# A change to a kernel

A Trainium2 kernel in Tile. Each change is traced through the code before it is run; then its result is given, and at the end why.

## The inputs

From the reference program:

~~~python
D_MODEL = 2048
BATCH = 1
SEQ = 256
DEPTH = 1
SB_HEADS = 8
SB_HEAD_DIM = 128
SB_WIDTH = SB_HEADS * SB_HEAD_DIM
Q_BLOCK = 128
S5_WIDTH = 1024
S5_GROUP = 16
S5_GROUPS = S5_WIDTH // S5_GROUP
S5_STATE = 64
ML_HEADS = 4
ML_HEAD_DIM = 256
ML_WIDTH = ML_HEADS * ML_HEAD_DIM
ML_CHUNK = 64
ML_CONV = 4
N_GROUPS = 4
EXPERTS_PER_GROUP = 8
N_EXPERTS = N_GROUPS * EXPERTS_PER_GROUP
TOP_K = 2
EXPERT_FF = 256
EPS = 1e-6
IN_SIZES = (SB_WIDTH, SB_WIDTH, SB_WIDTH,
            S5_WIDTH,
            ML_WIDTH, ML_WIDTH, ML_WIDTH, ML_WIDTH,
            ML_HEADS, ML_HEADS,
            D_MODEL, D_MODEL, D_MODEL)
IN_COLS = sum(IN_SIZES)
kernel_name = "hybrid_sb_s5_mlstm_hmoe_adaln"
~~~

## The kernel

This version passes the check below. Parts that the changes do not touch are left out, as marked.

~~~python
import math
from contextlib import ExitStack
import numpy as np
import concourse.bass as bass
import concourse.tile as tile
from concourse import mybir
from concourse._compat import with_exitstack
F32 = mybir.dt.float32
F32R = mybir.dt.float32r
I32 = mybir.dt.int32
AF = mybir.ActivationFunctionType
ALU = mybir.AluOpType
AX = mybir.AxisListType
PSUM = bass.MemoryType.PSUM
P = 128
D = 2048
T = 256
W = 1024
NE = 32
FF = 256
# ... lines 21 to 36 left out
def kernel_body(ctx: ExitStack, tc: tile.TileContext, A, out, dbg=None):
# ... lines 38 to 41 left out
    cp = pool("cp", bufs=1)
    st = pool("st", bufs=3)
    ps = pool("ps", bufs=4, space=PSUM)
    def psum(tag, name):
        return ps.tile([P, 512], F32, tag=tag, name=name)
    cst = cp.tile([P, CONST_COLS], F32, name="cst")
    nc.gpsimd.dma_start(out=cst, in_=A["consts"])
    ident = cst[:, 0:128]
# ... lines 50 to 52 left out
    ones = cst[:, 512:640]
    iota = cst[:, 640:768]
# ... lines 55 to 57 left out
    iota4 = cst[:, 1298:1302]
# ... lines 59 to 69 left out
    gmoe = cp.tile([P, 4, 4], F32, name="gmoe")
# ... lines 71 to 74 left out
    def load_raw(src_ap, shape, name, rp=None, bufs=None):
        raw = (rp or st).tile([P, 2048], F32, tag="raw", bufs=bufs, name=name)
        n = 1
        for s in shape:
            n *= s
        names = "abc"[:len(shape)]
        v = raw[:, :n]
        if len(shape) > 1:
            kw = {names[i]: shape[i] for i in range(len(shape))}
            v = v.rearrange(f"p ({' '.join(names)}) -> p {' '.join(names)}", **kw)
        nc.sync.dma_start(out=v, in_=src_ap)
        return v
    def split(src, shape, name):
        hi = st.tile([P, 1024], F32R, tag="hi", name=name + "h")
        lo = st.tile([P, 1024], F32R, tag="lo", name=name + "l")
        names = "abc"[:len(shape)]
        kw = {names[i]: shape[i] for i in range(len(shape))}
        hv, lv = hi, lo
        if len(shape) > 1:
            pat = f"p ({' '.join(names)}) -> p {' '.join(names)}"
            hv, lv = hi.rearrange(pat, **kw), lo.rearrange(pat, **kw)
        nc.scalar.copy(out=hv, in_=src)
        nc.vector.tensor_tensor(out=lv, in0=src, in1=hv.bitcast(F32), op=ALU.subtract)
        return hv, lv
    def wsplit(src_ap, name):
        raw = load_raw(src_ap, (4, 512), name)
        parts = [split(raw[:, 2 * h:2 * h + 2, :], (2, 512), f"{name}_{h}") for h in range(2)]
        return lambda kk: (parts[kk // 2][0][:, kk % 2], parts[kk // 2][1][:, kk % 2])
    def mm3(o, lhs, rhs, start, stop, **kw):
        nc.tensor.matmul(o, lhsT=lhs[0], rhs=rhs[0], start=start, stop=False, **kw)
        nc.tensor.matmul(o, lhsT=lhs[0], rhs=rhs[1], start=False, stop=False, **kw)
        nc.tensor.matmul(o, lhsT=lhs[1], rhs=rhs[0], start=False, stop=stop, **kw)
# ... lines 107 to 154 left out
    def transpose(o, i, n):
        nc.tensor.transpose(o, i, ident[:n, :n])
    def scoped(name, **kw):
        es = ExitStack()
        return es, es.enter_context(tc.tile_pool(name=name, bufs=1, reuse_waits="tile", **kw))
    dr = pool("dr", bufs=1, space=bass.MemoryType.DRAM)
# ... lines 161 to 163 left out
    modc = cp.tile([P, 6, 16], F32, name="modc")
    G1 = cp.tile([P, 16], F32, name="G1")
    def ada_cols(v, acc, ncols, kcols):
        pt = psum("ms", f"adac{v}_{kcols}")
# ... lines 168 to 187 left out
    def ada_rest():
        for v in (2, 3, 4, 5):
            for half in range(2):
                acc = pbp.tile([P, 1024], F32, tag="acc", bufs=1, name=f"accr{v}_{half}")
                for jr in range(4):
                    for kp in range(2):
                        c0 = v * D + 1024 * half
                        raw = load_raw(A["w_ada"][512 * jr:512 * jr + 512, c0:c0 + 1024]
# ... lines 196 to 211 left out
        for tt in range(2):
            junk = st.tile([P, D], F32, tag="raw", name=f"junk{tt}")
            nc.scalar.activation(junk, x_sb[:, tt, :], AF.Square, accum_out=ss[:, tt:tt + 1])
        nc.scalar.activation(rstd, ss, AF.Sqrt, bias=eps_t, scale=1.0 / D)
        nc.vector.reciprocal(rstd, rstd)
        for tt in range(2):
            nc.vector.tensor_scalar(x_sb[:, tt, :], x_sb[:, tt, :], rstd[:, tt:tt + 1], None, op0=ALU.mult)
    def hT_block(j):
        sl = slice(4 * j, 4 * j + 4)
# ... lines 221 to 223 left out
        for kp in range(2):
            pt = psum("ms", f"xT{j}_{kp}").rearrange("p (k t) -> p k t", k=2)
            for q in range(2):
                kk = 2 * kp + q
# ... lines 228 to 230 left out
            for q in range(2):
                kk = 2 * kp + q
                k = 4 * j + kk
                nc.scalar.activation(h[:, kk, :], pt[:, q, :], AF.Identity, bias=modc[:, 0, k:k + 1],
                                     scale=G1[:, k:k + 1])
        nc.scalar.copy(out=hT[0][:, sl, :], in_=h)
# ... lines 237 to 239 left out
    def s5_params():
# ... lines 241 to 254 left out
        V = nc.vector
        xr, xi = t32(), t32()
        V.tensor_tensor(out=v2(xr), in0=v2(lre), in1=dtb, op=ALU.mult)
        V.tensor_tensor(out=v2(xi), in0=v2(lim), in1=dtb, op=ALU.mult)
# ... lines 259 to 276 left out
        V.tensor_tensor(out=cm1, in0=sh, in1=sh, op=ALU.mult)
# ... lines 278 to 284 left out
        V.tensor_tensor(out=em, in0=em, in1=xc, op=ALU.mult)
        V.tensor_tensor(out=mk, in0=xc, in1=xr, op=ALU.is_equal)
        V.tensor_scalar(em2, er, 1.0, None, op0=ALU.subtract)
        V.tensor_tensor(out=em, in0=em, in1=em2, op=ALU.subtract)
        V.tensor_tensor(out=em, in0=em, in1=mk, op=ALU.mult)
        V.tensor_tensor(out=em, in0=em, in1=em2, op=ALU.add)
        nr, ni, lr = t32(), t32(), t32()
        V.tensor_tensor(out=nr, in0=em, in1=cm1, op=ALU.mult)
        V.tensor_tensor(out=nr, in0=nr, in1=em, op=ALU.add)
        V.tensor_tensor(out=nr, in0=nr, in1=cm1, op=ALU.add)
        V.tensor_tensor(out=ni, in0=er, in1=sn, op=ALU.mult)
        V.tensor_scalar(lr, cm1, 1.0, None, op0=ALU.add)
        V.tensor_tensor(out=lr, in0=lr, in1=er, op=ALU.mult)
        dn, t1, cr, ci = t32(), t32(), t32(), t32()
        V.tensor_tensor(out=dn, in0=lre, in1=lre, op=ALU.mult)
        V.tensor_tensor(out=t1, in0=lim, in1=lim, op=ALU.mult)
        V.tensor_tensor(out=dn, in0=dn, in1=t1, op=ALU.add)
        V.reciprocal(dn, dn)
        V.tensor_tensor(out=cr, in0=nr, in1=lre, op=ALU.mult)
        V.tensor_tensor(out=t1, in0=ni, in1=lim, op=ALU.mult)
        V.tensor_tensor(out=cr, in0=cr, in1=t1, op=ALU.add)
        V.tensor_tensor(out=cr, in0=cr, in1=dn, op=ALU.mult)
        V.tensor_tensor(out=ci, in0=ni, in1=lre, op=ALU.mult)
        V.tensor_tensor(out=t1, in0=nr, in1=lim, op=ALU.mult)
        V.tensor_tensor(out=ci, in0=ci, in1=t1, op=ALU.subtract)
        V.tensor_tensor(out=ci, in0=ci, in1=dn, op=ALU.mult)
        pt = psum("ms", "s5c")
# ... lines 312 to 319 left out
        V.tensor_copy(out=LI, in_=pt[:, 32:64])
        V.tensor_scalar(LIn, pt[:, 32:64], -1.0, None, op0=ALU.mult)
        V.tensor_copy(out=cf, in_=pt[:, 64:128].rearrange("p (r j) -> p r j", r=2))
# ... lines 323 to 334 left out
        for r, (a0, a1, op) in enumerate(((0, 1, ALU.subtract), (1, 0, ALU.add))):
            V.tensor_tensor(out=ta, in0=br, in1=cb(a0), op=ALU.mult)
            V.tensor_tensor(out=tb, in0=bi, in1=cb(a1), op=ALU.mult)
            for g in range(2):
                sl = slice(64 * g, 64 * g + 64)
# ... lines 340 to 352 left out
        for r, nm in enumerate(("s5_c_re", "s5_c_im")):
# ... lines 354 to 367 left out
        pt = psum("ms", "stgT")
        transpose(pt[:, :72], stg, 72)
        tapd = cp.tile([P, 72], F32, name="tapd")
        V.tensor_copy(out=tapd, in_=pt[:, :72])
        s5["tap"] = tapd[:, :64].rearrange("p (w c) -> p w c", w=4)
        s5["d"] = tapd[:, 64:72]
    def ev_copy(dst, c0, scale=None):
# ... lines 375 to 400 left out
    def s5_run():
# ... lines 402 to 405 left out
        V = nc.vector
        for tb in range(T // TB):
# ... lines 408 to 410 left out
            for r in range(2):
                for u4 in range(2):
                    bank = [psum("ms", f"bub{tb}_{r}_{u4}_{q}").rearrange("p (u t) -> p u t", u=4)
                            for q in range(4)]
                    for uu in range(4):
                        ut = 4 * u4 + uu
                        for q in range(4):
                            sl = slice(32 * q, 32 * q + 32)
# ... lines 419 to 423 left out
            for t in range(TB):
                cur = bu[:, :, :, t]
# ... lines 426 to 440 left out
            for u4 in range(2):
                pt = psum("ms", f"yc{tb}_{u4}").rearrange("p (u t) -> p u t", u=4)
                for uu in range(4):
                    ut = 4 * u4 + uu
                    for q in range(4):
                        sl = slice(32 * q, 32 * q + 32)
# ... lines 447 to 457 left out
        nc.scalar.copy(out=ygs[0], in_=yg)
        V.tensor_tensor(out=ygs[1], in0=yg, in1=ygs[0].bitcast(F32), op=ALU.subtract)
# ... lines 460 to 473 left out
    def gates_chunk():
# ... lines 475 to 479 left out
        wh = p1.tile([P, 16, 8], F32R, name="wifh")
        wl = p1.tile([P, 16, 8], F32R, name="wifl")
        nc.scalar.copy(out=wh, in_=wif)
        nc.vector.tensor_tensor(out=wl, in0=wif, in1=wh.bitcast(F32), op=ALU.subtract)
        bias8 = cp.tile([8, 1], F32, name="bias8")
        nc.gpsimd.dma_start(out=bias8[0:4], in_=A["ml_i_bias"].rearrange("(p o) -> p o", o=1))
        nc.gpsimd.dma_start(out=bias8[4:8], in_=A["ml_f_bias"].rearrange("(p o) -> p o", o=1))
        pt = psum("ms", "gif")
        for k in range(16):
            mm3(pt[:8, :T], (wh[:, k, :], wl[:, k, :]), (hT[0][:, k, :], hT[1][:, k, :]), k == 0, k == 15)
# ... lines 490 to 496 stand in the diff
        nc.scalar.activation(e4, f4, AF.Abs)
        nc.scalar.activation(e4, e4, AF.Exp, scale=-1.0)
        nc.scalar.activation(e4, e4, AF.Ln, bias=ones[:4, 0:1])
        V.scalar_tensor_tensor(f4, f4, 0.0, e4, op0=ALU.min, op1=ALU.subtract)
        on4 = cp.tile([4, T], F32, name="on4")
        nc.gpsimd.memset(on4, 1.0)
        V.tensor_tensor_scan(e4, on4, f4, 0.0, op0=ALU.mult, op1=ALU.add)
        F4 = e4
        a4 = i4
        V.tensor_tensor(out=a4, in0=i4, in1=F4, op=ALU.subtract)
        M4 = p1.tile([4, T], F32, name="M4")
        V.tensor_tensor_scan(M4, on4, a4, 0.0, op0=ALU.mult, op1=ALU.max)
        em4 = F4
        V.tensor_tensor(out=em4, in0=F4, in1=M4, op=ALU.add)
        nc.scalar.activation(em4, em4, AF.Exp, scale=-1.0)
# ... lines 512 to 515 left out
        V.tensor_copy(out=acol, in_=pa[:, :8].rearrange("p (s h) -> p s h", s=2))
# ... lines 517 to 524 left out
        V = nc.vector
# ... lines 526 to 532 left out
        nc.scalar.activation(E, E, AF.Exp, scale=-1.0)
# ... lines 534 to 544 left out
    def mlstm_out(h, hh, S, v_sb, o_sb, rec4, yd):
        V = nc.vector
        pn = psum("ms", f"num{h}").rearrange("p (v t) -> p v t", v=2)
        for vt in range(2):
            c0 = 256 * hh + 128 * vt
            for s in range(2):
                o, t0, t1 = SEG[s]
                nc.tensor.matmul(pn[:, vt, t0:t1], lhsT=v_sb[:, s, c0:c0 + 128], rhs=S[:, o:o + t1 - t0],
                                 start=(s == 0), stop=(s == 1))
        pr = psum("ms", f"rb{h}")
        nc.tensor.matmul(pr[:, :T], lhsT=sel4[:, h, :], rhs=rec4, start=True, stop=True)
        y = p1.tile([P, 2, T], F32, tag="mly", name=f"mly{h}")
# ... lines 557 to 563 stand in the diff
        nc.scalar.activation(r4, den_ps[:4, :T], AF.Abs)
        V.tensor_tensor(out=r4, in0=r4, in1=ml["em4"], op=ALU.max)
        V.reciprocal(r4, r4)
        return r4
    def sb_head(h, hh, qt, kt, v_sb, yd):
        V = nc.vector
        pz = psum("ms", f"z{h}")
        for s in range(2):
            o, t0, t1 = SEG[s]
            nc.tensor.matmul(pz[:, o:o + t1 - t0], lhsT=kt[:, hh, 128 * s:128 * s + 128], rhs=qt[:, hh, t0:t1],
# ... lines 574 to 577 left out
        nc.scalar.activation(l, l, AF.Exp, scale=-1.0)
        nc.scalar.activation(l, l, AF.Ln, bias=ones[:, 0:1])
        sp = p1.tile([P, 384], F32, tag="sbs", bufs=2, name=f"sbs{h}")
        V.scalar_tensor_tensor(sp, z, 0.0, l, op0=ALU.max, op1=ALU.add)
        V.scalar_tensor_tensor(l, z, 0.0, l, op0=ALU.min, op1=ALU.subtract)
        for o in (0, 256):
            V.tensor_tensor(out=sp[:, o:o + 128], in0=sp[:, o:o + 128], in1=lt, op=ALU.mult)
        pr = psum("ms", f"rest{h}")
        nc.tensor.matmul(pr[:, 0:256], lhsT=gt, rhs=sp[:, 0:256], start=True, stop=False)
        nc.tensor.matmul(pr[:, 128:256], lhsT=ones, rhs=sp[:, 256:384], start=False, stop=True)
        nc.tensor.matmul(pr[:, 256:384], lhsT=gt, rhs=sp[:, 256:384], start=True, stop=True)
        V.tensor_tensor(out=l, in0=l, in1=pr[:, :384], op=ALU.subtract)
        nc.scalar.activation(l, l, AF.Exp)
        for o in (0, 256):
            V.tensor_tensor(out=l[:, o:o + 128], in0=l[:, o:o + 128], in1=lt, op=ALU.mult)
        py = psum("ms", f"sy{h}")
        for s in range(2):
            o, t0, t1 = SEG[s]
            nc.tensor.matmul(py[:, t0:t1], lhsT=v_sb[:, s, 128 * hh:128 * hh + 128], rhs=l[:, o:o + t1 - t0],
# ... lines 597 to 603 stand in the diff
    mlq0 = {}
    def qk_tile(nm, i):
        mlq0[nm, i] = p1.tile([P, 4, T], F32, tag=f"{nm[-1]}{i}", name=f"{nm}{i}")
        return mlq0[nm, i]
    early = [ChanChunk(f"u{i}", rows4(w_in, COL["u"] + 512 * i), 16, hT, "mm", ev_copy(u_sb, 4 * i))
# ... lines 609 to 618 left out
    for _ in s5g:
# ... lines 620 to 648 left out
        for nm, t in (("mlq", mq), ("mlk", mk)):
# ... lines 650 to 655 left out
        for hh in range(2):
# ... lines 657 to 660 left out
        for hh in range(2):
            mlstm_out(2 * i + hh, hh, SS[hh], mv, mo, rec4, ymld)
    for i in range(2):
        sq, sk = qk_tile("sbq", i), qk_tile("sbk", i)
        for nm, t, sc in (("sbq", sq, 128.0 ** -0.5), ("sbk", sk, None)):
# ... lines 666 to 668 left out
        for hh in range(4):
# ... lines 670 to 679 left out
    def yload(nm, yd):
        y = ytiles(nm)
        raw = load_raw(yd, (8, T), nm + "r")
        nc.scalar.copy(out=y[0], in_=raw)
# ... lines 684 to 687 left out
        for c4 in range(4):
# ... lines 689 to 711 left out
    for _ in s5r:
# ... lines 713 to 716 left out
        for c4 in range(2):
# ... lines 718 to 720 left out
    for _ in adag:
# ... lines 722 to 724 left out
    mh = [cp.tile([P, 16, T], F32R, tag=f"H{i}", name=f"mh{i}") for i in range(2)]
    for c4 in range(4):
        sl = slice(4 * c4, 4 * c4 + 4)
        nc.scalar.copy(out=mh[0][:, sl, :], in_=mT[:, sl, :])
        nc.vector.tensor_tensor(out=mh[1][:, sl, :], in0=mT[:, sl, :], in1=mh[0][:, sl, :].bitcast(F32),
                                op=ALU.subtract)
# ... lines 731 to 762 stand in the diff
        nc.scalar.activation(r, r, AF.Sqrt, bias=eps_t, scale=1.0 / D)
# ... lines 764 to 812 stand in the diff
        mx = sm([P, 2], nm + "mx")
        V.tensor_reduce(out=mx, in_=src, axis=AX.X, op=ALU.max)
        oh = sm([P, 2, n], nm + "oh")
        mn = sm([P, 2], nm + "mn")
        V.tensor_tensor(out=oh, in0=src, in1=mx[:, :, None].to_broadcast([P, 2, n]), op=ALU.is_equal)
        V.scalar_tensor_tensor(oh, oh, -100.0, iot[:, None, :].to_broadcast([P, 2, n]), op0=ALU.mult, op1=ALU.add)
        V.tensor_reduce(out=mn, in_=oh, axis=AX.X, op=ALU.min)
        V.tensor_tensor(out=oh, in0=oh, in1=mn[:, :, None].to_broadcast([P, 2, n]), op=ALU.is_equal)
        return mx, oh
    gm, oh = first_max(G, 4, iota4, "g")
    prk = psum("ms", "rank")
# ... lines 824 to 849 stand in the diff
    gw = sm([P, 2], "gw")
    V.tensor_reduce(out=gw, in_=ex, axis=AX.X, op=ALU.add)
    V.reciprocal(gw, gw)
    eg4 = sm([P, 2, 8, 4], "eg4")
    V.tensor_tensor(out=eg4, in0=E.rearrange("p t g e -> p t e g"),
                    in1=oh[:, :, None, :].to_broadcast([P, 2, 8, 4]), op=ALU.mult)
    eg = sm([P, 2, 8], "eg")
    V.tensor_reduce(out=eg, in_=eg4, axis=AX.X, op=ALU.add)
# ... lines 858 to 862 left out
    V.tensor_tensor(out=dd, in0=v2, in1=v1, op=ALU.subtract)
    nc.scalar.activation(dd, dd, AF.Exp)
    w1t = sm([P, 2], "w1t")
    V.tensor_scalar(w1t, dd, 1.0, None, op0=ALU.add)
    V.reciprocal(w1t, w1t)
    V.tensor_tensor(out=w1t, in0=w1t, in1=gw, op=ALU.mult)
    V.tensor_tensor(out=dd, in0=dd, in1=w1t, op=ALU.mult)
    V.tensor_tensor(out=oh1, in0=oh1, in1=w1t[:, :, None].to_broadcast([P, 2, 8]), op=ALU.mult)
# ... lines 871 to 917 stand in the diff
        parts = [split(raw[:, :, 2 * h:2 * h + 2, :].rearrange("p w k f -> p k w f"), (2, 2, 256),
                       f"w13_{e}_{j}_{h}") for h in range(2)]
# ... lines 920 to 934 stand in the diff
        pt = psum("ms", f"hT{e}")
        for f in range(2):
            transpose(pt[:, 128 * f:128 * f + 128], s1[:, 128 * f:128 * f + 128], P)
        hh = [pd.tile([P, 2, 128], F32R, tag=f"hh{i}", bufs=2, name=f"hh{i}_{e}") for i in range(2)]
# ... lines 939 to 1053 stand in the diff
    s5_log_dt=(64,), s5_b_re=(64, 64, 16), s5_b_im=(64, 64, 16), s5_c_re=(64, 16, 64), s5_c_im=(64, 16, 64),
    s5_d=(W,), s5_w_glu=(W, W), p_sb=(W, D), p_s5=(W, D), p_ml=(W, D), w_out=(D, D), moe_w_group=(D, 4),
    moe_b_group=(4,), moe_w_router=(D, 32), moe_b_router=(32,), moe_w1=(NE, D, FF), moe_w3=(NE, D, FF),
    moe_w2=(NE, FF, D))
def kernel(**inputs):
    import concourse.bacc as bacc
# ... lines 1060 to 1072 left out
~~~

## The check

Each version is built for the chip and then run in the instruction-level simulator with its race detector on. The run must end, and the outputs must be finite and agree with the reference within bounds. A version can fail by a data race, a semaphore race, a deadlock, NaN or inf, wrong values, a read of memory that it has not written, or a refusal by the build. The simulator fills memory that was never written with NaN and refuses most reads of bytes that still belong to an earlier tile. Tile gives a tile its slot at its first write; tiles of one tag take their slots in the order in which the code first writes them, while other ready work may be reordered; a deadlock over slots is found when the kernel is built.

## Change 1, to the kernel above

~~~diff
--- before.py
+++ after.py
@@ -490,7 +490,7 @@
         g8 = p1.tile([8, T], F32, name="g8")
         nc.scalar.activation(g8, pt[:8, :T], AF.Identity, bias=bias8)
         f4 = p1.tile([4, T], F32, tag="f4", name="f4")
-        nc.sync.dma_start(out=f4, in_=g8[4:8, :])
+        nc.gpsimd.dma_start(out=f4, in_=g8[4:8, :])
         i4 = g8[0:4, :]
         V = nc.vector
         e4 = p1.tile([4, T], F32, name="e4")
@@ -557,7 +557,7 @@
         for vt in range(2):
             V.tensor_tensor(out=y[:, vt, :], in0=o_sb[:, 2 * hh + vt, :], in1=pr[:, :T], op=ALU.mult)
         V.tensor_tensor(out=y, in0=y, in1=pn, op=ALU.mult)
-        nc.sync.dma_start(out=yd[:, 2 * h:2 * h + 2, :], in_=y)
+        nc.gpsimd.dma_start(out=yd[:, 2 * h:2 * h + 2, :], in_=y)
     def mlstm_rec(den_ps):
         V = nc.vector
         r4 = p1.tile([4, T], F32, tag="f4", name="r4")
@@ -597,7 +597,7 @@
                              start=(s == 0), stop=(s == 1))
         y = p1.tile([P, T], F32, tag="sby", bufs=2, name=f"sby{h}")
         nc.scalar.copy(out=y, in_=py[:, :T])
-        nc.sync.dma_start(out=yd[:, h, :], in_=y)
+        nc.gpsimd.dma_start(out=yd[:, h, :], in_=y)
     w_in = A["w_in"]
     u_sb = pbp.tile([P, 8, T], F32, tag="u", name="u_sb")
     s5g = s5_params()
@@ -731,32 +731,66 @@
     p2s.close()
     pu.close()
     pb.close()
+    V = nc.vector
     pd = pool("pd", bufs=1, reuse_waits="tile")
     x1 = pd.tile([P, 2, D], F32, name="x1")
     nc.sync.dma_start(out=x1, in_=A["x"].rearrange("(t p) d -> p t d", p=P))
-    def bcast_rows(v, dst):
-        for j in range(4):
-            dg = pd.tile([P, 128, 4], F32, tag="dg", name=f"dg{v}{j}")
-            nc.vector.tensor_tensor(out=dg, in0=ident[:, :, None].to_broadcast([P, 128, 4]),
-                                    in1=modc[:, v, None, 4 * j:4 * j + 4].to_broadcast([P, 128, 4]), op=ALU.mult)
-            pt = psum("ms", f"bc{v}{j}")
-            nc.tensor.matmul(pt, lhsT=ones, rhs=dg.rearrange("p q k -> p (q k)"), start=True, stop=True)
-            nc.scalar.copy(out=dst[:, 512 * j:512 * j + 512], in_=pt)
-    gb = pd.tile([P, D], F32, tag="gb", name="g1b")
-    bcast_rows(2, gb)
+    grow = dr.tile([2, D], F32, name="grow")
+    def gate_row(i, v):
+        nc.gpsimd.dma_start(out=grow[i].rearrange("(j q k) -> q j k", q=P, k=4),
+                            in_=modc[:, v, :].rearrange("p (j k) -> p j k", k=4))
+        dst = pd.tile([P, D], F32, tag="gb", name=f"gb{v}")
+        nc.gpsimd.dma_start(out=dst, in_=grow[i].rearrange("(o c) -> o c", o=1).to_broadcast([P, D]))
+        return dst
+    gb1 = gate_row(0, 2)
+    wr = pd.tile([P, 16, 36], F32, name="wr")
+    for nm, n, o in (("moe_w_group", 4, 0), ("moe_w_router", 32, 4)):
+        wt = pd.tile([P, 4, 4 * n], F32, tag="jk", bufs=2, name=f"{nm}_t")
+        nc.gpsimd.dma_start(out=wt, in_=A[nm].rearrange("(j p k) c -> p j (k c)", p=P, k=4))
+        nc.gpsimd.tensor_copy(out=wr[:, :, o:o + n], in_=wt.rearrange("p j (k c) -> p (j k) c", k=4))
+    rb = pd.tile([1, 36], F32, name="rb")
+    nc.gpsimd.dma_start(out=rb[:, 0:4], in_=A["moe_b_group"].rearrange("(o c) -> o c", o=1))
+    nc.gpsimd.dma_start(out=rb[:, 4:36], in_=A["moe_b_router"].rearrange("(o c) -> o c", o=1))
+    G2 = cp.tile([P, 16], F32, name="G2")
+    V.scalar_tensor_tensor(G2, modc[:, 4, :], 1.0, gmoe.rearrange("p j k -> p (j k)"), op0=ALU.add, op1=ALU.mult)
+    wg = pd.tile([P, 16, 36], F32, name="wg")
+    V.tensor_tensor(out=wg, in0=wr, in1=G2[:, :, None].to_broadcast([P, 16, 36]), op=ALU.mult)
     ssp = cp.tile([P, 2, 4], F32, name="ssp")
-    jk = pd.tile([P, 512], F32, tag="jk", bufs=2, name="jk0")
+    L2 = pd.tile([P, 36], F32, name="L2")
+    def shift_logits():
+        pt = psum("ms", "l2r")
+        for k in range(16):
+            nc.tensor.matmul(pt[:1, :36], lhsT=modc[:, 3, k:k + 1], rhs=wr[:, k, :], start=(k == 0), stop=(k == 15))
+        row = pd.tile([1, 36], F32, name="l2row")
+        V.tensor_tensor(out=row, in0=pt[:1, :36], in1=rb, op=ALU.add)
+        pt = psum("ms", "l2b")
+        nc.tensor.matmul(pt[:, :36], lhsT=ones[0:1, :], rhs=row, start=True, stop=True)
+        V.tensor_copy(out=L2, in_=pt[:, :36])
+    lps = {}
     def ev_out(c4):
         def f(tt, b):
             sl = slice(512 * c4, 512 * c4 + 512)
             tmp = pd.tile([P, 512], F32, tag="jk", bufs=2, name=f"ot{c4}{tt}")
-            nc.vector.tensor_tensor(out=tmp, in0=b, in1=gb[:, sl], op=ALU.mult)
-            nc.vector.tensor_tensor(out=x1[:, tt, sl], in0=x1[:, tt, sl], in1=tmp, op=ALU.add)
-            nc.scalar.activation(tmp, x1[:, tt, sl], AF.Square, accum_out=ssp[:, tt, c4:c4 + 1])
+            V.tensor_tensor(out=tmp, in0=b, in1=gb1[:, sl], op=ALU.mult)
+            V.tensor_tensor(out=x1[:, tt, sl], in0=x1[:, tt, sl], in1=tmp, op=ALU.add)
+            sq = pd.tile([P, 512], F32, tag="sq", name=f"sq1_{c4}{tt}")
+            nc.scalar.activation(sq, x1[:, tt, sl], AF.Square, accum_out=ssp[:, tt, c4:c4 + 1])
+            if c4 == 0 and tt == 0:
+                lps["b"] = psum("ms", "logits")
+            pt = psum("ms", f"x1T{c4}{tt}").rearrange("p (k t) -> p k t", k=4)
+            for kk in range(4):
+                transpose(pt[:, kk, :], x1[:, tt, 512 * c4 + kk:512 * c4 + 512:4], P)
+            xt = pd.tile([P, 4, 128], F32, tag="x1T", bufs=2, name=f"x1Ts{c4}{tt}")
+            V.tensor_copy(out=xt, in_=pt)
+            for kk in range(4):
+                nc.tensor.matmul(lps["b"][:, 36 * tt:36 * tt + 36], lhsT=xt[:, kk, :], rhs=wg[:, 4 * c4 + kk, :],
+                                 start=(c4 == 0 and kk == 0 and tt == 0), stop=(c4 == 3 and kk == 3),
+                                 skip_group_check=True)
+            if c4 == 0 and tt == 1:
+                shift_logits()
         return f
     for c4 in range(4):
         TokChunk(f"wo{c4}", rows_kp(A["w_out"], 512 * c4), 16, mh, "mm", ev_out(c4)).run()
-    V = nc.vector
     def rstd_of(ssparts, nm):
         r = cp.tile([P, 2], F32, name=nm)
         V.tensor_reduce(out=r, in_=ssparts, axis=AX.X, op=ALU.add)
@@ -764,49 +798,13 @@
         V.reciprocal(r, r)
         return r
     r2 = rstd_of(ssp, "r2")
-    G2 = cp.tile([P, 16], F32, name="G2")
-    V.scalar_tensor_tensor(G2, modc[:, 4, :], 1.0, gmoe.rearrange("p j k -> p (j k)"), op0=ALU.add, op1=ALU.mult)
-    xnt = [pd.tile([P, D], F32, tag="XG1", bufs=3, name=f"xn2_{i}") for i in range(2)]
-    xs = [cp.tile([P, 2, D], F32R, tag=f"H{i}", name=f"xs{i}") for i in range(2)]
-    for tt in range(2):
-        V.tensor_scalar(xnt[tt], x1[:, tt, :], r2[:, tt:tt + 1], None, op0=ALU.mult)
-    h2t = [pd.tile([P, 8, T], F32, tag="XG0", bufs=3, name=f"h2T{i}") for i in range(2)]
-    for j in range(4):
-        for kp in range(2):
-            pt = psum("ms", f"h2p{j}{kp}").rearrange("p (k t) -> p k t", k=2)
-            for q in range(2):
-                kk = 2 * kp + q
-                for tt in range(2):
-                    transpose(pt[:, q, tt * 128:tt * 128 + 128], xnt[tt][:, 512 * j + kk:512 * j + 512:4], P)
-            for q in range(2):
-                k = 4 * j + 2 * kp + q
-                if q == 0:
-                    nc.scalar.activation(h2t[k // 8][:, k % 8, :], pt[:, q, :], AF.Identity, bias=modc[:, 3, k:k + 1],
-                                         scale=G2[:, k:k + 1])
-                else:
-                    V.tensor_scalar(h2t[k // 8][:, k % 8, :], pt[:, q, :], G2[:, k:k + 1], modc[:, 3, k:k + 1], op0=ALU.mult,
-                                    op1=ALU.add)
-    wr = pd.tile([P, 16, 36], F32, name="wr")
-    for nm, n, o in (("moe_w_group", 4, 0), ("moe_w_router", 32, 4)):
-        wt = pd.tile([P, 4, 4 * n], F32, tag="jk", bufs=2, name=f"{nm}_t")
-        nc.gpsimd.dma_start(out=wt, in_=A[nm].rearrange("(j p k) c -> p j (k c)", p=P, k=4))
-        nc.gpsimd.tensor_copy(out=wr[:, :, o:o + n], in_=wt.rearrange("p j (k c) -> p (j k) c", k=4))
-    rb = pd.tile([P, 36], F32, name="rb")
-    nc.gpsimd.dma_start(out=rb[:, 0:4], in_=A["moe_b_group"].rearrange("(o c) -> o c", o=1).to_broadcast([P, 4]))
-    nc.gpsimd.dma_start(out=rb[:, 4:36], in_=A["moe_b_router"].rearrange("(o c) -> o c", o=1).to_broadcast([P, 32]))
-    pl = psum("ms", "logits")
-    for tt in range(2):
-        for k in range(16):
-            nc.tensor.matmul(pl[:, 36 * tt:36 * tt + 36], lhsT=h2t[k // 8][:, k % 8, 128 * tt:128 * tt + 128], rhs=wr[:, k, :],
-                             start=(k == 0), stop=(k == 15))
-    for tt in range(2):
-        nc.scalar.copy(out=xs[0][:, tt, :], in_=xnt[tt])
-        V.tensor_tensor(out=xs[1][:, tt, :], in0=xnt[tt], in1=xs[0][:, tt, :].bitcast(F32), op=ALU.subtract)
+    gb2 = gate_row(1, 5)
     def sm(shape, nm):
         return pd.tile(shape, F32, name=nm)
     lg = sm([P, 2, 36], "lg")
-    V.tensor_tensor(out=lg, in0=pl[:, :72].rearrange("p (t c) -> p t c", t=2),
-                    in1=rb[:, None, :].to_broadcast([P, 2, 36]), op=ALU.add)
+    for tt in range(2):
+        V.scalar_tensor_tensor(lg[:, tt, :], lps["b"][:, 36 * tt:36 * tt + 36], r2[:, tt:tt + 1], L2, op0=ALU.mult,
+                               op1=ALU.add)
     G = lg[:, :, 0:4]
     E = lg[:, :, 4:36].rearrange("p t (g e) -> p t g e", g=4)
     def first_max(src, n, iot, nm):
@@ -824,26 +822,50 @@
     nc.tensor.matmul(prk[:, 0:4], lhsT=lt, rhs=oh[:, 0, :], start=True, stop=True)
     nc.tensor.matmul(prk[:, 4:8], lhsT=ones, rhs=oh[:, 0, :], start=True, stop=False)
     nc.tensor.matmul(prk[:, 4:8], lhsT=lt, rhs=oh[:, 1, :], start=False, stop=True)
+    xs = [cp.tile([P, 2, D], F32R, tag=f"H{i}", name=f"xs{i}") for i in range(2)]
+    def xs_piece(tt, c):
+        sl = slice(1024 * c, 1024 * c + 1024)
+        nc.scalar.activation(xs[0][:, tt, sl], x1[:, tt, sl], AF.Copy, scale=r2[:, tt:tt + 1])
+        V.scalar_tensor_tensor(xs[1][:, tt, sl], x1[:, tt, sl], r2[:, tt:tt + 1], xs[0][:, tt, sl].bitcast(F32),
+                               op0=ALU.mult, op1=ALU.subtract)
+    xs_piece(0, 0)
     rk4 = sm([P, 2, 4], "rk4")
     V.tensor_tensor(out=rk4, in0=prk[:, :8].rearrange("p (t g) -> p t g", t=2), in1=oh, op=ALU.mult)
     rank = sm([P, 2], "rank_t")
     V.tensor_reduce(out=rank, in_=rk4, axis=AX.X, op=ALU.add)
     sel = pd.tile([P, 2, 4, 128], F32R, name="sel")
-    for tt in range(2):
-        for g in range(4):
+    def sel_group(g):
+        for tt in range(2):
             V.tensor_scalar(sel[:, tt, g, :], iota, rank[:, tt:tt + 1], oh[:, tt, g:g + 1], op0=ALU.is_equal,
                             op1=ALU.mult)
-    cnt_ps = psum("ms", "cnt")
-    for tt in range(2):
-        nc.tensor.matmul(cnt_ps[:1, 0:4], lhsT=ones[:, 0:1], rhs=oh[:, tt, :], start=(tt == 0), stop=(tt == 1))
-    big = pd.tile([1, 4], F32, name="big")
-    cnt2 = pd.tile([1, 2], F32, name="cnt2")
-    V.tensor_reduce(out=cnt2[:, 0:1], in_=cnt_ps[:1, 0:4], axis=AX.X, op=ALU.max)
-    V.tensor_scalar(big, cnt_ps[:1, 0:4], 128.5, 8.0, op0=ALU.is_ge, op1=ALU.mult)
-    V.tensor_tensor(out=big, in0=big, in1=iota4[:1], op=ALU.mult)
-    V.tensor_reduce(out=cnt2[:, 1:2], in_=big, axis=AX.X, op=ALU.max)
-    cnti = pd.tile([1, 2], I32, name="cnti")
-    V.tensor_copy(out=cnti, in_=cnt2)
+    sel_group(0)
+    xs_piece(1, 0)
+    xs_piece(0, 1)
+    xs_piece(1, 1)
+    def gather(g):
+        XG = [pd.tile([P, 16, P], F32R, tag=f"XG{i}", bufs=2, name=f"XG{i}_{g}") for i in range(2)]
+        for j in range(4):
+            pt = psum("ms", f"xg{g}{j}").rearrange("p (k s) -> p k s", k=4)
+            for kk in range(4):
+                for i in range(2):
+                    for tt in range(2):
+                        nc.tensor.matmul(pt[:, kk, :], lhsT=xs[i][:, tt, 512 * j + kk:512 * j + 512:4],
+                                         rhs=sel[:, tt, g, :], start=(i == 0 and tt == 0),
+                                         stop=(i == 1 and tt == 1))
+            h = pd.tile([P, 4, P], F32, tag="x1T", bufs=2, name=f"hg{g}{j}")
+            for kk in range(4):
+                k = 4 * j + kk
+                if kk % 2 == 0:
+                    nc.scalar.activation(h[:, kk, :], pt[:, kk, :], AF.Identity, bias=modc[:, 3, k:k + 1],
+                                         scale=G2[:, k:k + 1])
+                else:
+                    V.tensor_scalar(h[:, kk, :], pt[:, kk, :], G2[:, k:k + 1], modc[:, 3, k:k + 1], op0=ALU.mult,
+                                    op1=ALU.add)
+            xh, xl = (XG[i][:, 4 * j:4 * j + 4, :] for i in range(2))
+            nc.scalar.copy(out=xh, in_=h)
+            V.tensor_tensor(out=xl, in0=h, in1=xh.bitcast(F32), op=ALU.subtract)
+        return XG
+    XG = gather(0)
     ex = sm([P, 2, 4], "ex")
     V.tensor_tensor(out=ex, in0=G, in1=gm[:, :, None].to_broadcast([P, 2, 4]), op=ALU.subtract)
     nc.scalar.activation(ex, ex, AF.Exp)
@@ -871,47 +893,41 @@
     V.tensor_tensor(out=oh2, in0=oh2, in1=dd[:, :, None].to_broadcast([P, 2, 8]), op=ALU.mult)
     within = sm([P, 2, 8], "within")
     V.tensor_tensor(out=within, in0=oh1, in1=oh2, op=ALU.add)
-    selT = pd.tile([P, 4, T], F32R, name="selT")
     gg = pd.tile([P, 4, 8], F32, name="gg")
-    pg = psum("ms", "gg")
-    for g in range(4):
+    def slot_gates(g):
+        pg = psum("ms", f"gg{g}")
         for tt in range(2):
-            nc.tensor.matmul(pg[:, 8 * g:8 * g + 8], lhsT=sel[:, tt, g, :].bitcast(F32), rhs=within[:, tt, :],
+            nc.tensor.matmul(pg[:, :8], lhsT=sel[:, tt, g, :].bitcast(F32), rhs=within[:, tt, :],
                              start=(tt == 0), stop=(tt == 1))
-    V.tensor_copy(out=gg, in_=pg[:, :32].rearrange("p (g e) -> p g e", g=4))
-    for g2 in range(2):
-        pt = psum("ms", f"selT{g2}").rearrange("p (g t) -> p g t", g=2)
-        for gi in range(2):
-            for tt in range(2):
-                transpose(pt[:, gi, 128 * tt:128 * tt + 128], sel[:, tt, 2 * g2 + gi, :].bitcast(F32), P)
-        nc.scalar.copy(out=selT[:, 2 * g2:2 * g2 + 2, :], in_=pt)
-    def gather(pr):
-        XG = [[None, None], [None, None]]
-        for j in range(4):
-            if j % 2 == 0:
-                for i in range(2):
-                    XG[i][j // 2] = pd.tile([P, 8, T], F32R, tag=f"XG{i}", bufs=3, name=f"XG{i}_{pr}_{j}")
-            for kp in range(2):
-                pt = psum("ms", f"xg{pr}{j}{kp}").rearrange("p (k s) -> p k s", k=2)
-                for q in range(2):
-                    kk = 2 * kp + q
-                    for i in range(2):
-                        for tt in range(2):
-                            nc.tensor.matmul(pt[:, q, :], lhsT=xs[i][:, tt, 512 * j + kk:512 * j + 512:4],
-                                             rhs=sel[:, tt, 2 * pr:2 * pr + 2, :].rearrange("p g s -> p (g s)"),
-                                             start=(i == 0 and tt == 0), stop=(i == 1 and tt == 1))
-                h = pd.tile([P, 2, T], F32, tag="hg", bufs=2, name=f"hg{pr}{j}{kp}")
-                k0 = 4 * j + 2 * kp
-                for q in range(2):
-                    k = k0 + q
-                    nc.scalar.activation(h[:, q, :], pt[:, q, :], AF.Identity, bias=modc[:, 3, k:k + 1],
-                                         scale=G2[:, k:k + 1])
-                xh, xl = (XG[i][k0 // 8][:, k0 % 8:k0 % 8 + 2, :] for i in range(2))
-                nc.scalar.copy(out=xh, in_=h)
-                V.tensor_tensor(out=xl, in0=h, in1=xh.bitcast(F32), op=ALU.subtract)
-        return XG
+        V.tensor_copy(out=gg[:, g, :], in_=pg[:, :8])
+    def sel_T(g):
+        pt = psum("ms", f"selT{g}")
+        for tt in range(2):
+            transpose(pt[:, 128 * tt:128 * tt + 128], sel[:, tt, g, :].bitcast(F32), P)
+        o = pd.tile([P, T], F32R, tag="selT", bufs=2, name=f"selTs{g}")
+        nc.scalar.copy(out=o, in_=pt[:, :T])
+        return o
+    slot_gates(0)
+    for g in range(1, 4):
+        sel_group(g)
+    cnt_ps = psum("ms", "cnt")
+    for tt in range(2):
+        nc.tensor.matmul(cnt_ps[:1, 0:4], lhsT=ones[:, 0:1], rhs=oh[:, tt, :], start=(tt == 0), stop=(tt == 1))
+    big = pd.tile([1, 4], F32, name="big")
+    cnt2 = pd.tile([1, 2], F32, name="cnt2")
+    V.tensor_reduce(out=cnt2[:, 0:1], in_=cnt_ps[:1, 0:4], axis=AX.X, op=ALU.max)
+    V.tensor_scalar(big, cnt_ps[:1, 0:4], 128.5, 8.0, op0=ALU.is_ge, op1=ALU.mult)
+    V.tensor_tensor(out=big, in0=big, in1=iota4[:1], op=ALU.mult)
+    V.tensor_reduce(out=cnt2[:, 1:2], in_=big, axis=AX.X, op=ALU.max)
+    cnti = pd.tile([1, 2], I32, name="cnti")
+    V.tensor_copy(out=cnti, in_=cnt2)
+    nraw = [0]
+    def moe_raw(name):
+        nraw[0] += 1
+        rp = st if nraw[0] % 5 in (0, 2, 4) else pd
+        return rp.tile([P, 2048], F32, tag="raw", bufs=3 if rp is st else 2, name=name)
     def moe_w13(e, j):
-        raw = st.tile([P, 2048], F32, tag="raw", name=f"w13_{e}_{j}").rearrange("p (w k f) -> p w k f", w=2, k=4)
+        raw = moe_raw(f"w13_{e}_{j}").rearrange("p (w k f) -> p w k f", w=2, k=4)
         for wi, nm in enumerate(("moe_w1", "moe_w3")):
             nc.sync.dma_start(out=raw[:, wi], in_=A[nm][e, 512 * j:512 * j + 512, :]
                               .rearrange("(p k) f -> p k f", k=4))
@@ -920,15 +936,14 @@
         def get(kk):
             return tuple(parts[kk // 2][i][:, kk % 2].rearrange("p w f -> p (w f)") for i in range(2))
         return get
-    def expert(e, XG, gi, py):
+    def expert_in(e, XG):
         g, el = divmod(e, 8)
         ph = psum("ms", f"h{e}")
         for j in range(4):
             w = moe_w13(e, j)
             for kk in range(4):
                 k = 4 * j + kk
-                sl = slice(128 * gi, 128 * gi + 128)
-                mm3(ph, (XG[0][k // 8][:, k % 8, sl], XG[1][k // 8][:, k % 8, sl]), w(kk), k == 0, k == 15)
+                mm3(ph, (XG[0][:, k, :], XG[1][:, k, :]), w(kk), k == 0, k == 15)
         s1 = pd.tile([P, FF], F32, tag="s1", bufs=2, name=f"s1_{e}")
         nc.scalar.activation(s1, ph[:, :FF], AF.Silu)
         V.scalar_tensor_tensor(s1, ph[:, FF:], gg[:, g, el:el + 1], s1, op0=ALU.mult, op1=ALU.mult)
@@ -939,115 +954,153 @@
         pv = pt[:, :256].rearrange("p (f s) -> p f s", f=2)
         nc.scalar.copy(out=hh[0], in_=pv)
         V.tensor_tensor(out=hh[1], in0=pv, in1=hh[0].bitcast(F32), op=ALU.subtract)
+        return hh
+    def expert_out(e, hh, py):
+        el = e % 8
+        w = []
         for f in range(2):
-            raw = load_raw(A["moe_w2"][e, 128 * f:128 * f + 128, :], (2048,), f"w2_{e}_{f}")
+            raw = moe_raw(f"w2_{e}_{f}")
+            nc.sync.dma_start(out=raw, in_=A["moe_w2"][e, 128 * f:128 * f + 128, :])
+            w.append(raw)
+        for f in range(2):
             for half in range(2):
-                wh, wl = split(raw[:, 1024 * half:1024 * half + 1024], (1024,), f"w2s_{e}_{f}_{half}")
+                wh, wl = split(w[f][:, 1024 * half:1024 * half + 1024], (1024,), f"w2s_{e}_{f}_{half}")
                 for c in range(2):
                     sl = slice(512 * c, 512 * c + 512)
                     mm3(py[2 * half + c], (hh[0][:, f], hh[1][:, f]), (wh[:, sl], wl[:, sl]),
                         el == 0 and f == 0, el == 7 and f == 1)
-    gb2 = pd.tile([P, D], F32, tag="gb", name="g2b")
-    bcast_rows(5, gb2)
-    ss2 = cp.tile([P, 2, 4], F32, name="ss2")
-    def combine(lhs, rhs, nm):
+    def last_out(e, hh, py):
+        w = []
+        for half in range(2):
+            raw = moe_raw(f"w2_{e}_{half}").rearrange("p (f c) -> p f c", f=2)
+            nc.sync.dma_start(out=raw, in_=A["moe_w2"][e, :, 1024 * half:1024 * half + 1024]
+                              .rearrange("(f p) c -> p f c", p=P))
+            w.append(raw)
+        for c in range(4):
+            sl = slice(512 * (c % 2), 512 * (c % 2) + 512)
+            wh, wl = split(w[c // 2][:, :, sl], (2, 512), f"w2s_{e}_{c}")
+            for f in range(2):
+                mm3(py[c], (hh[0][:, f], hh[1][:, f]), (wh[:, f], wl[:, f]), False, f == 1)
+    def evac(yh, g, py, c):
+        sl = slice(512 * c, 512 * c + 512)
+        t = pd.tile([P, 512], F32, tag="jk", bufs=2, name=f"yt{g}_{c}")
+        V.tensor_tensor(out=t, in0=py[c], in1=gb2[:, sl], op=ALU.mult)
+        nc.scalar.copy(out=yh[0][:, sl], in_=t)
+        V.tensor_tensor(out=yh[1][:, sl], in0=t, in1=yh[0][:, sl].bitcast(F32), op=ALU.subtract)
+    def combine(lhs, rhs, nm, c, after=None):
+        sl = slice(512 * c, 512 * c + 512)
         for tt in range(2):
+            pt = psum("ms", f"sc{nm}{tt}{c}")
+            for i, r in enumerate(rhs):
+                nc.tensor.matmul(pt, lhsT=lhs[:, 128 * tt:128 * tt + 128], rhs=r[:, sl],
+                                 start=(i == 0), stop=(i == len(rhs) - 1))
+            V.tensor_tensor(out=x1[:, tt, sl], in0=x1[:, tt, sl], in1=pt, op=ALU.add)
+            if after is not None:
+                after(c, tt, sl)
+    def overflow():
+        load = dict(min_val=0, skip_runtime_bounds_check_because="counted in the kernel")
+        _, (nmax,) = nc.values_load_multi_w_load_instructions(cnti[0:1, 0:1], max_val=T, **load)
+        with tc.If(nmax > 128):
+            _, (e0,) = nc.values_load_multi_w_load_instructions(cnti[0:1, 1:2], engines=[mybir.EngineType.SP],
+                                                                max_val=24, **load)
+            rk2 = pd.tile([P, 2], F32, name="rk2")
+            V.tensor_scalar(rk2, rank, 128.0, None, op0=ALU.subtract)
+            so = pd.tile([P, 2, 128], F32R, tag="x1T", bufs=2, name="so")
+            for tt in range(2):
+                V.tensor_scalar(so[:, tt, :], iota, rk2[:, tt:tt + 1], None, op0=ALU.is_equal)
+            soT = pd.tile([P, T], F32, tag="x1T", bufs=2, name="soT")
+            pt = psum("ms", "soTp")
+            for tt in range(2):
+                transpose(pt[:, 128 * tt:128 * tt + 128], so[:, tt, :].bitcast(F32), P)
+            nc.scalar.copy(out=soT, in_=pt[:, :T])
+            go = pd.tile([P, 8], F32, name="go")
+            pt = psum("ms", "gop")
+            for tt in range(2):
+                nc.tensor.matmul(pt[:, :8], lhsT=so[:, tt, :].bitcast(F32), rhs=within[:, tt, :], start=(tt == 0),
+                                 stop=(tt == 1))
+            V.tensor_copy(out=go, in_=pt[:, :8])
+            xo = pd.tile([P, 16, P], F32, tag="XG0", bufs=2, name="xo")
+            for k in range(16):
+                c0 = 512 * (k // 4) + k % 4
+                pt = psum("ms", f"xo{k}")
+                for i in range(2):
+                    for tt in range(2):
+                        nc.tensor.matmul(pt[:, :128], lhsT=xs[i][:, tt, c0:c0 + 509:4], rhs=so[:, tt, :],
+                                         start=(i == 0 and tt == 0), stop=(i == 1 and tt == 1))
+                nc.scalar.activation(xo[:, k, :], pt[:, :128], AF.Identity, bias=modc[:, 3, k:k + 1],
+                                     scale=G2[:, k:k + 1])
+            py2 = [psum("mm", f"yo{c}") for c in range(4)]
+            for el in range(8):
+                ph = psum("ms", f"ho{el}")
+                for j in range(4):
+                    raw = st.tile([P, 2048], F32, tag="raw", name=f"o13_{el}_{j}")
+                    rv = raw.rearrange("p (w k f) -> p w k f", w=2, k=4)
+                    for wi, nm in enumerate(("moe_w1", "moe_w3")):
+                        nc.sync.dma_start(out=rv[:, wi], in_=A[nm][bass.ds(e0 + el, 1), 512 * j:512 * j + 512, :]
+                                          .rearrange("o (p k) f -> p (o k) f", k=4))
+                    for kk in range(4):
+                        k = 4 * j + kk
+                        nc.tensor.matmul(ph, lhsT=xo[:, k, :], rhs=rv[:, :, kk, :], start=(k == 0), stop=(k == 15))
+                s1 = pd.tile([P, FF], F32, tag="s1", bufs=2, name=f"so1_{el}")
+                nc.scalar.activation(s1, ph[:, :FF], AF.Silu)
+                V.scalar_tensor_tensor(s1, ph[:, FF:], go[:, el:el + 1], s1, op0=ALU.mult, op1=ALU.mult)
+                pt = psum("ms", f"hoT{el}")
+                for f in range(2):
+                    transpose(pt[:, 128 * f:128 * f + 128], s1[:, 128 * f:128 * f + 128], P)
+                ho = pd.tile([P, 2, P], F32, tag="hh0", bufs=2, name=f"ho_{el}")
+                nc.scalar.copy(out=ho, in_=pt[:, :T].rearrange("p (f s) -> p f s", f=2))
+                for f in range(2):
+                    raw = st.tile([P, 2048], F32, tag="raw", name=f"o2_{el}_{f}")
+                    nc.sync.dma_start(out=raw, in_=A["moe_w2"][bass.ds(e0 + el, 1), 128 * f:128 * f + 128, :]
+                                      .rearrange("o p n -> p (o n)"))
+                    for c in range(4):
+                        nc.tensor.matmul(py2[c], lhsT=ho[:, f, :], rhs=raw[:, 512 * c:512 * c + 512],
+                                         start=(el == 0 and f == 0), stop=(el == 7 and f == 1))
+            yo = pd.tile([P, D], F32, tag="XG0", bufs=2, name="yo")
             for c in range(4):
-                sl = slice(512 * c, 512 * c + 512)
-                pt = psum("ms", f"sc{nm}{tt}{c}")
-                for i, r in enumerate(rhs):
-                    nc.tensor.matmul(pt, lhsT=lhs[:, 128 * tt:128 * tt + 128], rhs=r[:, sl],
-                                     start=(i == 0), stop=(i == len(rhs) - 1))
-                tmp = pd.tile([P, 512], F32, tag="jk", bufs=2, name=f"sct{nm}{tt}{c}")
-                V.tensor_tensor(out=tmp, in0=pt, in1=gb2[:, sl], op=ALU.mult)
-                V.tensor_tensor(out=x1[:, tt, sl], in0=x1[:, tt, sl], in1=tmp, op=ALU.add)
-    XG = None
+                V.tensor_tensor(out=yo[:, 512 * c:512 * c + 512], in0=py2[c], in1=gb2[:, 512 * c:512 * c + 512],
+                                op=ALU.mult)
+            for c in range(4):
+                combine(soT, [yo], "o", c)
+    pend = None
     for g in range(4):
-        if g % 2 == 0:
-            XG = gather(g // 2)
         py = [psum("mm", f"y{g}_{c}") for c in range(4)]
+        cur, XGn = XG, None
         for el in range(8):
-            expert(8 * g + el, XG, g % 2, py)
-        yh = [pd.tile([P, D], F32R, tag=f"Y{i}", name=f"yh{i}_{g}") for i in range(2)]
-        for c in range(4):
-            sl = slice(512 * c, 512 * c + 512)
-            nc.scalar.copy(out=yh[0][:, sl], in_=py[c])
-            V.tensor_tensor(out=yh[1][:, sl], in0=py[c], in1=yh[0][:, sl].bitcast(F32), op=ALU.subtract)
+            e = 8 * g + el
+            hh = expert_in(e, cur)
+            (last_out if e == NE - 1 else expert_out)(e, hh, py)
+            if el == 0 and pend is not None:
+                sT = sel_T(g - 1)
+                for c in range(4):
+                    combine(sT, pend, str(g - 1), c)
+            if el == 4 and g < 3:
+                slot_gates(g + 1)
+                XG = gather(g + 1)
         if g < 3:
-            combine(selT[:, g, :], yh, str(g))
-    load = dict(min_val=0, skip_runtime_bounds_check_because="counted in the kernel")
-    _, (nmax,) = nc.values_load_multi_w_load_instructions(cnti[0:1, 0:1], max_val=T, **load)
-    with tc.If(nmax > 128):
-        _, (e0,) = nc.values_load_multi_w_load_instructions(cnti[0:1, 1:2], engines=[mybir.EngineType.SP],
-                                                            max_val=24, **load)
-        rk2 = pd.tile([P, 2], F32, name="rk2")
-        V.tensor_scalar(rk2, rank, 128.0, None, op0=ALU.subtract)
-        so = pd.tile([P, 2, 128], F32R, tag="hg", bufs=2, name="so")
-        for tt in range(2):
-            V.tensor_scalar(so[:, tt, :], iota, rk2[:, tt:tt + 1], None, op0=ALU.is_equal)
-        soT = pd.tile([P, T], F32, tag="hg", bufs=2, name="soT")
-        pt = psum("ms", "soTp")
-        for tt in range(2):
-            transpose(pt[:, 128 * tt:128 * tt + 128], so[:, tt, :].bitcast(F32), P)
-        nc.scalar.copy(out=soT, in_=pt[:, :T])
-        go = pd.tile([P, 8], F32, name="go")
-        pt = psum("ms", "gop")
-        for tt in range(2):
-            nc.tensor.matmul(pt[:, :8], lhsT=so[:, tt, :].bitcast(F32), rhs=within[:, tt, :], start=(tt == 0),
-                             stop=(tt == 1))
-        V.tensor_copy(out=go, in_=pt[:, :8])
-        xo = pd.tile([P, 16, P], F32, tag="XG0", bufs=3, name="xo")
-        for k in range(16):
-            c0 = 512 * (k // 4) + k % 4
-            pt = psum("ms", f"xo{k}")
-            for i in range(2):
-                for tt in range(2):
-                    nc.tensor.matmul(pt[:, :128], lhsT=xs[i][:, tt, c0:c0 + 509:4], rhs=so[:, tt, :],
-                                     start=(i == 0 and tt == 0), stop=(i == 1 and tt == 1))
-            nc.scalar.activation(xo[:, k, :], pt[:, :128], AF.Identity, bias=modc[:, 3, k:k + 1],
-                                 scale=G2[:, k:k + 1])
-        py2 = [psum("mm", f"yo{c}") for c in range(4)]
-        for el in range(8):
-            ph = psum("ms", f"ho{el}")
-            for j in range(4):
-                raw = st.tile([P, 2048], F32, tag="raw", name=f"o13_{el}_{j}")
-                rv = raw.rearrange("p (w k f) -> p w k f", w=2, k=4)
-                for wi, nm in enumerate(("moe_w1", "moe_w3")):
-                    nc.sync.dma_start(out=rv[:, wi], in_=A[nm][bass.ds(e0 + el, 1), 512 * j:512 * j + 512, :]
-                                      .rearrange("o (p k) f -> p (o k) f", k=4))
-                for kk in range(4):
-                    k = 4 * j + kk
-                    nc.tensor.matmul(ph, lhsT=xo[:, k, :], rhs=rv[:, :, kk, :], start=(k == 0), stop=(k == 15))
-            s1 = pd.tile([P, FF], F32, tag="s1", bufs=2, name=f"so1_{el}")
-            nc.scalar.activation(s1, ph[:, :FF], AF.Silu)
-            V.scalar_tensor_tensor(s1, ph[:, FF:], go[:, el:el + 1], s1, op0=ALU.mult, op1=ALU.mult)
-            pt = psum("ms", f"hoT{el}")
-            for f in range(2):
-                transpose(pt[:, 128 * f:128 * f + 128], s1[:, 128 * f:128 * f + 128], P)
-            ho = pd.tile([P, 2, P], F32, tag="ho", name=f"ho_{el}")
-            nc.scalar.copy(out=ho, in_=pt[:, :T].rearrange("p (f s) -> p f s", f=2))
-            for f in range(2):
-                raw = st.tile([P, 2048], F32, tag="raw", name=f"o2_{el}_{f}")
-                nc.sync.dma_start(out=raw, in_=A["moe_w2"][bass.ds(e0 + el, 1), 128 * f:128 * f + 128, :]
-                                  .rearrange("o p n -> p (o n)"))
-                for c in range(4):
-                    nc.tensor.matmul(py2[c], lhsT=ho[:, f, :], rhs=raw[:, 512 * c:512 * c + 512],
-                                     start=(el == 0 and f == 0), stop=(el == 7 and f == 1))
-        yo = pd.tile([P, D], F32, tag="XG0", bufs=3, name="yo")
-        for c in range(4):
-            nc.scalar.copy(out=yo[:, 512 * c:512 * c + 512], in_=py2[c])
-        combine(soT, [yo], "o")
-    combine(selT[:, 3, :], yh, "3")
+            pend = [pd.tile([P, D], F32R, tag=f"Y{i}", name=f"yh{i}_{g}") for i in range(2)]
+            for c in range(4):
+                evac(pend, g, py, c)
+        if g == 2:
+            overflow()
+    sT = sel_T(3)
+    fg = pd.tile([P, D], F32, tag="XG0", bufs=2, name="fg")
+    nc.gpsimd.dma_start(out=fg, in_=A["final_g"].rearrange("(o c) -> o c", o=1).to_broadcast([P, D]))
+    ss3 = cp.tile([P, 2, 4], F32, name="ss3")
+    def square(c, tt, sl):
+        sq = pd.tile([P, 512], F32, tag="sq", name=f"sq{tt}{c}")
+        nc.scalar.activation(sq, x1[:, tt, sl], AF.Square, accum_out=ss3[:, tt, c:c + 1])
+    pend = [pd.tile([P, D], F32R, tag=f"Y{i}", name=f"yh{i}_3") for i in range(2)]
+    for c in range(4):
+        evac(pend, 3, py, c)
+        combine(sT, pend, "3", c, square)
+    r3 = rstd_of(ss3, "r3")
     for tt in range(2):
-        for c in range(4):
-            sl = slice(512 * c, 512 * c + 512)
-            tmp = pd.tile([P, 512], F32, tag="jk", bufs=2, name=f"sq{tt}{c}")
-            nc.scalar.activation(tmp, x1[:, tt, sl], AF.Square, accum_out=ss2[:, tt, c:c + 1])
-    fg = load_raw(A["final_g"].rearrange("(o c) -> o c", o=1).to_broadcast([P, D]), (D,), "fg")
-    r3 = rstd_of(ss2, "r3")
-    for tt in range(2):
-        V.scalar_tensor_tensor(x1[:, tt, :], x1[:, tt, :], r3[:, tt:tt + 1], fg, op0=ALU.mult, op1=ALU.mult)
-        nc.sync.dma_start(out=out[128 * tt:128 * tt + 128, :], in_=x1[:, tt, :])
+        for h in range(2):
+            sl = slice(1024 * h, 1024 * h + 1024)
+            V.scalar_tensor_tensor(x1[:, tt, sl], x1[:, tt, sl], r3[:, tt:tt + 1], fg[:, sl], op0=ALU.mult,
+                                   op1=ALU.mult)
+            nc.sync.dma_start(out=out[128 * tt:128 * tt + 128, sl], in_=x1[:, tt, sl])
 _SHAPES = dict(
     x=(T, D), c=(D,), norm_mix_g=(D,), norm_moe_g=(D,), final_g=(D,), w_ada=(D, 6 * D), b_ada=(6 * D,),
     w_in=(D, 14344), ml_conv=(4, 2 * W), ml_i_bias=(4,), ml_f_bias=(4,), s5_lam_re=(64, 64), s5_lam_im=(64, 64),
~~~

### Trace

1. Hunks, in order.
- Hunks 1–3: the DMAs of `f4` and of the two `y` stores into `yd` move from `nc.sync` to `nc.gpsimd`.
- Hunk 4: `gate_row` via DRAM `grow` [2,2048] replaces `bcast_rows` (tag `gb`); `wr`, `rb` [1,36] and `G2` move up; new `wg`, `L2`, tags `sq`, `x1T`; logits accumulate in one `ms` tile.
- Hunk 5: `xnt`, `h2t` removed; `gb2`; `lg` from `lps["b"]`, `r2`, `L2`.
- Hunk 6: `xs_piece`, `sel_group`, per-group `gather` (`XG0`/`XG1` bufs 2).
- Hunk 7: `slot_gates`, `sel_T`, count block moved, `moe_raw` over `st` and `pd`.
- Hunks 8–9: `expert_in`/`expert_out`/`last_out`, `evac`, new `combine`, `overflow` after g=2, `fg` in `XG0`, split final stores.

2. Queue moves. The operands are the SBUF tiles `g8`, `f4`, `y` and the tile `yd`; none is PSUM. No transpose is asked. `yload` reads `yd` back into an F32 raw. Tile orders the readers through the tiles, whichever queue issues.

3. `gate_row` layout. The old matmul gave `dst[:, 512j+4q+k] = modc[q, v, 4j+k]`. The new store writes `grow[i]` as `(j q k) -> q j k` from `p (j k) -> p j k`: element 512j+4q+k gets `modc[q,v,4j+k]`. For j=3, q=127, k=3 that is 2047, the last element. The layouts agree. Is the read-back ordered? The Trainium skill, DMA: Bandwidth & Descriptors, warns that one queue does not order two DMAs; `grow = dr.tile(...)` is a pool tile, so Tile puts the completion wait between them. `gb2` takes the single `gb` slot after the last `gb1` read at c4=3, which the code issues earlier. `modc[:, 2..5]` comes from `ada_rest`, drained by `for _ in adag` above this block.

4. Logit algebra. Old: ((x1·r2)·G2 + shift)·wr + rb. New: r2·(x1·`wg`) + `L2`, with `wg = wr·G2` and `L2 = shift·wr + rb`. `wr[p, 4j+k]` holds row 512j+4p+k. The transpose of `x1[:, tt, 512*c4+kk:512*c4+512:4]` puts column 512c4+4p+kk on partition p, paired with `wg[:, 4*c4+kk]`. For c4=2, kk=1 both name 1025+4p. `x1[:, tt, sl]` is updated before the transpose in the same call. `row` is [1,36]; `ones[0:1, :]` spreads it over 128 partitions, so all of `L2` is written at c4=0, tt=1, before `lg`.

5. Two groups in the logits bank: does one clear the other? The Trainium skill, PSUM — Partial Sum Buffer, says a start clears the bits of the whole bank, and that one start on the first matmul with disjoint columns works.
- c4=0, tt=0, kk=0: start, bank bits cleared, columns 0–35 written; kk=1..3 add.
- c4=0, tt=1, kk=0: no start, columns 36–71 clear, overwrite; the rest add.
- c4=1..3: both ranges add; stop at kk=3 of c4=3.

`start=(c4 == 0 and kk == 0 and tt == 0)` fires once. The starts of `l2r`, `l2b` and the transposes land in other live tiles, hence other banks. The body of `TokChunk` is left out; tt=0's `xt` is the first `x1T` tile written, ahead of tt=1's.

6. `ms` slots during `wo`: `logits` holds 1 of 4 until `lg`. `x1T..`, `l2r` and `l2b` are each freed by one VectorE read, so three slots rotate. `TokChunk` is given `"mm"`. No cycle forms.

7. `xs`. hi = f32r(x1·r2) on ScalarE, lo = x1·r2 − hi on VectorE, both SBUF. Pieces (0,0), (1,0), (0,1), (1,1) cover all 2×2048 columns before `gather(0)`. The `H` slots free when `wo3` has read `mh`. The first `combine` that changes `x1` comes at g=1, after these reads.

8. `gather(g)`. Four 128-column groups fill 512 columns of one bank; each group's four matmuls are issued before the next start, so a start clears only finished groups. `XG[i][:, k, :]` is [128,128] as `expert_in` reads it. `sel` group 0 is written before `gather(0)` and `slot_gates(0)`; groups 1–3 before the loop. `gg[:, g+1]` is written at el=4 of group g. `cur` keeps the old `XG` after the reassignment.

9. `XG0` slots (2): XG_0 A; XG_1 B (g=0, el=4); XG_2 A (g=1, XG_0 finished at e=7); XG_3 B (g=2, XG_1 finished at e=15). In `overflow`, XG_2 finished at e=23, so `xo` takes A; its last read is el=7, then `yo` takes A. XG_3 keeps B. `fg` takes A afterwards. Every wait points backwards.

10. `Y` (1 slot each) and `mm` (4). `evac(g)` needs `combine(g-1)`, issued at el=0 of group g. `py` of g+1 needs `evac(g)`, issued before. At g=2 `evac` precedes `overflow()`, so `py2` finds four free banks; `py` of g=3 follows. Inside the `If`, `so` and `soT` take both `x1T` slots after the last `hg3`; `ho` [P,2,128] fits `hh0` after e=23. The last `pend` waits for `combine("2")` at e=24, already issued.

11. `moe_raw`. Counts 1..6 give pd, st, pd, st, st, pd; 7..12 give st, pd, st, st, pd, st. At most two raws are needed together (`w[0]`, `w[1]`): 5,6 are st+pd; 23,24 pd+st; 29,30 st+st of three. Both pools suffice. `split` needs two `hi` of three.

12. `last_out`, e=31. `(f p) c -> p f c` puts FF row 128f+p on partition p, matching `hh[:, f]`. For c=3: `w[1][:, :, 512:1024]` is output columns 1536–2047, into `py[3]`. Start is False, since e=24 started each bank; stop at f=1.

13. `evac` scales by `gb2` before the scatter. `gb2` depends on the column only and `sel` is 0/1, so the product commutes. `yo` is scaled likewise. Groups 0, 1, 2 combine at g=1, 2, 3; group 3 at the end, after the overflow, with `square` filling all 8 `ss3` columns. Each VectorE op has one PSUM input at most; GpSimd touches none.

14. Space in `pd`, KiB. Old: x1 16, dg 2, gb 8, jk 4, XG 48, wr 2.25, sel 4, selT 4, hg 4, s1 2, hh 4, Y 16, ho 1 = 115.25. New: x1 16, gb 8, jk 4, XG 32, raw 16, wr+wg 4.5, sq 2, x1T 4, sel 4, selT 2, s1 2, hh 4, Y 16 = 114.5, plus `L2` and `l2row` at 144 bytes each. The pool does not grow.

15. No step found a fault. The riskiest new access is the tt=1 accumulation into `lps["b"][:, 36:72]` without its own start; the single `start=(c4 == 0 and kk == 0 and tt == 0)` with `skip_group_check=True` closes it. Next are the `XG0` reuse around the mid-loop `If`, closed by `xo` ending before `yo`, and a possible build check on a new operand form. The version is expected to pass.

Verdict before the run: it passes the check (chance of passing: 80 in 100).

### Result

The version deadlocked.

~~~text
DeadlockException: Deadlock detected!
Tile xo_16002 (needed by I-15983, BassTileConditionalBlock from kernel.py::1003) is waiting for a slot of tag 'XG0' of pool 'pd' (bufs=2); only 1 of that tag's slots is held (by XG0_3_15419), but this control-flow block can't start until as many are free as its body uses.
Tile w13_25_0_16713 (needed by I-16714, InstDMACopy from kernel.py::932) is waiting for a slot of tag 'raw' of pool 'pd' (bufs=2); all of that tag's slots are held by w13_24_1_16552, w13_24_3_16598.
If the tiles on a line above must be live at the same time, raise bufs= for their tag or give some of them another tag.
  line 1122, in kernel: with tile.TileContext(nc) as tc:
~~~

## Trying a fix

The first line says that the conditional block needs `xo` but cannot start until tag `XG0` of `pd` has as many free slots as its body uses. The body writes two tiles of that tag, `xo` and `yo`, and `bufs=2`. `gather(3)`, called at g=2, el=4, has filled `XG0_3`, whose readers are experts 24 to 31, all after `overflow()`. One slot therefore stays held. Step 9 reused one slot for `xo` and then `yo`, but the block asks for both at its start. The second line likely follows: `w13_24_0` takes a `st` raw behind the block's raws, so the splits of `w13_24_1` and `w13_24_3` stay queued and `w13_25_0` waits. The change set this off with `bufs=2` and the mid-loop `overflow()`. The body must need only one `XG0` slot. Tag `raw` of `st` has `yo`'s size, is already used to its full count in the body and is held by nothing across the block; a third `XG0` buffer would cost 8 KiB.

~~~diff
--- before.py
+++ after.py
@@ -1057,5 +1057,5 @@
                         nc.tensor.matmul(py2[c], lhsT=ho[:, f, :], rhs=raw[:, 512 * c:512 * c + 512],
                                          start=(el == 0 and f == 0), stop=(el == 7 and f == 1))
-            yo = pd.tile([P, D], F32, tag="XG0", bufs=2, name="yo")
+            yo = st.tile([P, D], F32, tag="raw", name="yo")
             for c in range(4):
                 V.tensor_tensor(out=yo[:, 512 * c:512 * c + 512], in0=py2[c], in1=gb2[:, 512 * c:512 * c + 512],
~~~

The body now uses one `XG0` slot, and the one that `XG0_2` leaves after expert 23 is free while `XG0_3` keeps the other. `yo` follows the last `o2` raws in the three `st` slots, so the block's demand and the space totals stay the same. `x1T`, `hh0`, `s1`, `mm` and `ms` have earlier users that all finish before the block. The remaining risk is a fault that the deadlock hid, in a race or in the rewritten logits. Chance of passing: 77 in 100.

The patched version passed the check.

The run confirms that the build orders the block once its body writes one `XG0` tile. It does not test the reading of the second message line, which the try marks as likely and which rests on write order. The patch cures the fault for the check, though it was not run on a chip. It keeps the mid-loop `overflow()` and `bufs=2`. Inside the branch `yo` now waits for a `raw` slot of `st`. The result does not show whether the run took that branch, so the pass bears out the build of the block, not the values that its body computes.

## Why change 1 failed

The rule comes from the message: where, as with `XG0` here, the body's tiles hold none of a tag's slots yet, a `tc.If` block starts only when as many slots of the tag are free as its body uses, up to its `bufs`. The body's two `XG0` tiles count as two, although the last read of the first precedes the first write of the second.

Before the change the same two tiles had `bufs=3`, and the block came after the last expert, when every gathered tile was released.

On a chip. The build stops while the instructions are being ordered, so no program exists and nothing reaches a chip.

The trace in hindsight. Step 9 reached the place and closed it wrongly: "`xo` takes A; its last read is el=7, then `yo` takes A. XG_3 keeps B." It assumed that tiles inside `tc.If` take and hand on slots one at a time, as in straight-line code, and never counted the block's demand at entry. "Every wait points backwards" is therefore false: the block waits for readers placed after it. Step 15 repeats the error with "closed by `xo` ending before `yo`".

The totals of step 14 recount correctly (115.25 and 114.5 KiB), and so does the order of pools in step 11. The shared logits bank of step 5 was not tested by the failing build, since nothing was run. The patched version ran with it and passed.

To carry over. When a `tc.If` block moves ahead of code that still reads a tile of a tag the block also uses, or that tag's `bufs` shrinks, and the body's tiles hold none of that tag's slots yet, count the tiles of that tag that the body is the first to write, up to its `bufs` (the body writes eight `s1` tiles in two slots), against the slots free at block entry. Tiles whose lifetimes do not overlap inside the body, as `xo` and `yo` here, did not share the one free slot.
